# A change to a kernel

A Trainium2 kernel in raw Bass. Each change is traced through the code before it is run; then its result is given, and at the end why.

## The inputs

From the reference program:

~~~python
D_MODEL = 2048
BATCH = 1
SEQ = 256
DEPTH = 2
DEC_BATCH = 8
DEC_SEQ = 1
PAST_LEN = 2048
PAGE_SIZE = 128
N_A_LAYERS = DEPTH // 2
N_B_LAYERS = DEPTH - N_A_LAYERS
RMS_EPS = 1e-6
D_POOL = D_MODEL
POOL_WINDOWS = (2, 4, 8, 16)
N_POOL_GROUPS = len(POOL_WINDOWS)
POOL_GROUP_DIM = D_POOL // N_POOL_GROUPS
POOL_STATE = max(POOL_WINDOWS) - 1
HEAD_DIM = 128
DIL_PATTERNS = ((128, 1), (512, 4), (2048, 16))
N_DIL_GROUPS = len(DIL_PATTERNS)
HEADS_PER_GROUP = D_MODEL // 256
N_KV_HEADS = HEADS_PER_GROUP // 2
KV_DIM = N_KV_HEADS * HEAD_DIM
DIL_BLOCK = 128
MAX_WINDOW = max(w for w, _ in DIL_PATTERNS)
N_MEM = 256
MEM_HEADS = 4
MEM_HEAD_DIM = 128
MEM_DIM = MEM_HEADS * MEM_HEAD_DIM
D_FF = -(-8 * D_MODEL // (3 * 256)) * 256
kernel_name = 'yoco_pool_dilated_mem_decoder_step'
~~~

The reference program's inputs, by name, type and shape:

~~~text
x_prompt: float32 [1, 256, 2048]
x_sample: float32 [8, 1, 2048]
mem_prompt: float32 [1, 256, 2048]
state_pool: float32 [1, 8, 15, 2048]
cache_win_k: float32 [8, 2048, 4, 128]
cache_win_v: float32 [8, 2048, 4, 128]
cache_mem_k: float32 [2, 8, 256, 4, 128]
cache_mem_v: float32 [2, 8, 256, 4, 128]
norm_mix: float32 [2, 2048]
norm_mem_q: float32 [2, 2048]
norm_mem_kv: float32 [2, 2048]
norm_ffn: float32 [2, 2048]
pool_w_in: float32 [1, 2048, 2048]
pool_w_group: float32 [1, 4, 512, 512]
pool_scale: float32 [1, 2048]
pool_w_out: float32 [1, 2048, 2048]
norm_kv: float32 [2048]
w_k_shared: float32 [2048, 512]
w_v_shared: float32 [2048, 512]
dil_w_q: float32 [1, 2048, 3072]
dil_w_o: float32 [1, 1024, 2048]
mem_w_q: float32 [2, 2048, 512]
mem_w_k: float32 [2, 2048, 512]
mem_w_v: float32 [2, 2048, 512]
mem_w_o: float32 [2, 512, 2048]
ffn_w_gate: float32 [2, 2048, 5632]
ffn_w_up: float32 [2, 2048, 5632]
ffn_w_down: float32 [2, 5632, 2048]
norm_final: float32 [2048]
~~~

## The kernel

This version passes the check below. Parts that the changes do not touch are left out, as marked.

~~~python
from contextlib import ExitStack
import numpy as np
import concourse.bass as bass
from concourse import mybir
F32 = mybir.dt.float32
F32R = mybir.dt.float32r
ALU = mybir.AluOpType
ACT = mybir.ActivationFunctionType
AX = mybir.AxisListType
P = 128
D = 2048
DC = D // P
TP = 256
TS = 8
T = TP + TS
FF = 5632
FC = FF // P
MEMD = 512
NH_MEM = 4
KVH = 4
NG = 3
NH = 8
DILS = (1, 4, 16)
PAST = 2048
WIN_KEYS = 128
NST = 15
# ... lines 27 to 46 left out
N0, G0 = {}, {}
_n = _g = 0
for _name, _nb, _ni in PHASES:
    N0[_name], G0[_name] = _n, _g
# ... lines 51 to 59 left out
for _l in range(2):
    CACHED += [((f"mk{_l}", i), s) for i, s in enumerate((9, 10, 5, 9))]
# ... lines 62 to 65 left out
CACHED_SLOT = dict(CACHED)
CACHED_LAND, _c = {}, [0] * 31
for _k, _s in CACHED:
    _c[_s] += 48 if _k[0][0] == "d" else 32 if _k == ("state", 0) else 16
    CACHED_LAND[_k] = _c[_s]
H0 = {"p": 0, "z": 8, "m0": 16, "f0": 21, "dil": 43, "m1": 52, "f1": 57}
GEN = {"memkv0": 0, "mix0": 1, "memq0": 2, "ffn0": 3, "kv": 4, "mix1": 5, "memq1": 6, "ffn1": 7}
E0 = {"m0": 0, "dil": NH_MEM + 2, "m1": NH_MEM + 2 + NH + 2}
# ... lines 74 to 84 stand in the diff
    (y_p, y_s, pool_p, pool_s, wk_p, wv_p, k_s, v_s, mem_k_p, mem_v_p) = o
    ctx = ExitStack()
    with ctx:
        def sb(name, shape, dt=F32):
            return ctx.enter_context(nc.sbuf_tensor(name, shape, dt))
        def sem(name):
            return ctx.enter_context(nc.semaphore(name))
        with nc.sbuf_tensor("whi", [P, NSPLIT, BLK], F32R) as whi:
            pass
        whi_flat = sb("whi_flat", [P, NSPLIT, BLK])
        with nc.sbuf_tensor("wlo", [P, NSPLIT, BLK], F32R) as wlo:
# ... lines 96 to 99 left out
        with nc.sbuf_tensor("xs", [P, DC, 2, T], F32R) as xs:
            pass
        xs_flat = sb("xs_flat", [P, DC * 2 * T])
        with nc.sbuf_tensor("hA", [P, 8, 2, T], F32R) as hA:
            pass
        hA_flat = sb("hA_flat", [P, 8 * 2 * T])
        with nc.sbuf_tensor("hB", [P, 8, 2, T], F32R) as hB:
            pass
        att = sb("att", [P, 16 * T])
        mKT = sb("mKT", [P, 2, NH_MEM, TP])
        mV = sb("mV", [P, 2, 2, MEMD])
        kv_flat = sb("kv_flat", [P, KVH * T + 2 * MEMD])
        KT = kv_flat[:, 0:KVH * T].rearrange("p (h t) -> p h t", h=KVH)
# ... lines 113 to 124 left out
        tmp = sb("tmp", [P, 2360])
# ... lines 126 to 139 left out
        def KTm(b):
            home, at = ((kx, 0), (att, 4 * T), (kx, BLK), (hA_flat, 8 * T))[b // 2]
            return home[:, at + (b % 2) * 1024:at + (b % 2 + 1) * 1024].rearrange("p (h j) -> p h j", h=NH_MEM)
        QzD = att[:, 3168:3936].rearrange("p (g b k h) -> p g b k h", g=NG, b=TS, k=KVH)
        QzM = att[:, 3936:4064].rearrange("p (b h c) -> p b h c", b=TS, h=NH_MEM)
        gateF = tmp[:, 0:2 * T].rearrange("p (m t) -> p m t", m=2)
        siluF = tmp[:, 2 * T:4 * T].rearrange("p (m t) -> p m t", m=2)
        upF = tmp[:, 4 * T:6 * T].rearrange("p (m t) -> p m t", m=2)
# ... lines 148 to 160 stand in the diff
        VT = att[:, 2048:2048 + 4 * T].rearrange("p (h t) -> p h t", h=KVH)
        S = tmp[:, 0:1152]
        def scores_of(h):
            return (kx[:, 3096:3864], xs_flat[:, 7744:8128]) if h == NH - 1 else (S[:, 0:768], S[:, 768:1152])
        Pn = tmp[:, 1152:1536]
        PT = tmp[:, 1552:1936]
        Pm = tmp[:, 0:1024].rearrange("p (a q j) -> p a q j", a=2, q=2)
        PTm = tmp[:, 1024:1536].rearrange("p (k t) -> p k t", k=2)
        PsD = tmp[:, 0:774].rearrange("p (b g j) -> p b g j", b=2, g=NG)
        PsDf = tmp[:, 0:774].rearrange("p (b j) -> p b j", b=2)
        PTzD = tmp[:, 776:1544].rearrange("p (g b k h) -> p g b k h", g=NG, b=TS, k=KVH)
        PTzM = tmp[:, 1808:2064].rearrange("p (k b h c) -> p k b h c", k=2, b=TS, h=NH_MEM)
# ... lines 173 to 180 left out
        acc = ctx.enter_context(nc.psum_tensor("acc", [P, 4, 512], F32))
        ab = ctx.enter_context(nc.psum_tensor("ab", [P, 4, 512], F32))
        ident_in, gains_in, mask_in = sem("ident_in"), sem("gains_in"), sem("mask_in")
        raw_in = [[sem(f"raw_in{i}_{half}") for half in range(2)] for i in range(NSPLIT)]
        hi_ready, lo_ready = sem("hi_ready"), sem("lo_ready")
        half_used = sem("half_used")
        turned = sem("turned")
        acc_free = sem("acc_free")
        high_ready, low_ready = sem("high_ready"), sem("low_ready")
        xs_ready = sem("xs_ready")
        xs_high = sem("xs_high")
        h_ready = sem("h_ready")
        stat_ready, std_ready = sem("stat_ready"), sem("std_ready")
        ones_ready = sem("ones_ready")
        sq_ready, sq_added = sem("sq_ready"), sem("sq_added")
        xhi_ready, rows_summed, diag_ready = sem("xhi_ready"), sem("rows_summed"), sem("diag_ready")
        silu_ready = sem("silu_ready")
        zeros_ready = sem("zeros_ready")
        s_ready, s_free = sem("s_ready"), sem("s_free")
        nb_ready, e_ready, p_ready = sem("nb_ready"), sem("e_ready"), sem("p_ready")
        t_ready, pt_ready = sem("t_ready"), sem("pt_ready")
        o_ready, os_ready = sem("o_ready"), sem("os_ready")
        scored = sem("scored")
        kt_ready, kt_free = sem("kt_ready"), sem("kt_free")
        qz_ready = sem("qz_ready")
        v_used = sem("v_used")
        cached_in = [sem(f"cached_in{i}") for i in range(31)]
        y_ready = sem("y_ready")
        y_out = [sem("y_out0"), sem("y_out1")]
        rms_ready = sem("rms_ready")
        y_stored = sem("y_stored")
        stored = [sem("stored0"), sem("stored1")]
# ... lines 213 to 218 stand in the diff
            def following(eng, which):
                seen[which.name] = seen.get(which.name, 0) + 1
                eng.wait_ge(which, seen[which.name])
            return following
        def kcols(w, k0, nk, c0, nco):
# ... lines 224 to 282 left out
        def load_cached(eng, key):
            kind, i = key
            done = cached_in[CACHED_SLOT[key]]
            if kind == "mem":
                eng.dma_start(cached(key), a["mem_prompt"][0, i * P:(i + 1) * P, :]).then_inc(done, 16)
            elif key == ("x", 0):
                eng.dma_start(cached(key), a["x_prompt"][0, 0:P, :]).then_inc(done, 16)
            elif key == ("x", 1):
                eng.dma_start(cached(key), a["x_prompt"][0, P:2 * P, :]).then_inc(done, 16)
            elif kind == "x":
                eng.dma_start(cached(key), a["x_sample"][:, 0, :].rearrange("b (h c) -> (b h) c", h=2)).then_inc(done, 16)
            elif kind == "state":
                rows = a["state_pool"][0].rearrange("b t c -> (b t) c")
                for j in range(2):
                    eng.dma_start(cached(key, j)[0:TS * NST, :], rows[:, 1024 * j:1024 * (j + 1)]).then_inc(done, 16)
            elif kind[0] == "m":
                src = a["cache_mem_k" if kind[1] == "k" else "cache_mem_v"][int(kind[2]), 2 * i:2 * i + 2]
                eng.dma_start(cached(key).rearrange("p (b k c) -> p b k c", b=2, k=2),
                              src.rearrange("b (k p) h d -> p b k (h d)", p=P)).then_inc(done, 16)
            else:
                src = a["cache_win_k" if kind == "dk" else "cache_win_v"][i].rearrange("t h d -> t (h d)")
                for g, d in enumerate(DILS):
                    rows = src[PAST - WIN_KEYS * d:PAST, :].rearrange("(p q) c -> p q c", q=d)[:, 0, :]
                    eng.dma_start(cached(key, g), rows).then_inc(done, 16)
        def cached_landed(eng, key):
            eng.wait_ge(cached_in[CACHED_SLOT[key]], CACHED_LAND[key])
        def landed(eng, n, half, more=0):
# ... lines 310 to 316 left out
        def output_item(k):
            c, j = divmod(k, 2)
            rows, dst = (P, raw[:, c, :]) if c < 2 else (TS, att[0:TS, 0:D])
# ... lines 320 to 326 left out
        def _(eng):
# ... lines 328 to 354 left out
            def cols(w, k0, nk, c):
# ... lines 356 to 384 left out
            for c in range(3):
                dst, src = (y_p[0, c * P:(c + 1) * P, :], raw[:, c, :]) if c < 2 else (y_s[:, 0, :], att[0:TS, 0:D])
                for k in range(2):
                    eng.wait_ge(y_out[k], c + 1)
                    cols = slice(k * 1024, (k + 1) * 1024)
                    eng.dma_start(dst[:, cols], src[:, cols]).then_inc(y_stored, 16)
            eng.wait_ge(y_stored, 16 * 6)
        @block.scalar
        def _(eng):
# ... lines 394 to 421 left out
            def side_copy(k, out):
                eng.wait_ge(side_turned, k + 1)
                rows, width = out.shape
                nc.scalar.copy(out, ab[0:rows, 0:2, :].rearrange("p b c -> p (b c)")[:, 0:width]).then_inc(side_free, 1)
            def copy_item(g, out, in_):
                eng.wait_ge(acc_free, g)
                nc.scalar.copy(out, in_).then_inc(acc_free, 1)
            def gain_column(gen, m):
                return GAIN["kv"][0] + m if gen == "kv" else GAIN[gen[:-1]][int(gen[-1])] + m
            def squares(gen, j, g):
                q = SQ0[gen]
                eng.wait_ge(acc_free, g + 1)
# ... lines 434 to 436 left out
            def high_tiles(gen, m0, g=None):
                if g is not None:
                    eng.wait_ge(acc_free, g + 1)
                for m in (m0, m0 + 1):
                    c = gain_column(gen, m)
                    nc.scalar.activation(xs[:, m, 0, :], x[:, m, :], ACT.Copy, scale=gains[:, c:c + 1]).then_inc(xs_high, 1)
# ... lines 443 to 485 left out
            def ffn(l):
                for part in range(3):
                    n, g, turns = N0[f"f{l}g{part}"], G0[f"f{l}g{part}"], PARTS[part] // 2
                    def turn(i):
# ... lines 490 to 494 left out
                        eng.wait_ge(acc_free, 2 * i + (g + 1))
# ... lines 496 to 523 left out
            def high_x(gen, m, src, width):
                c = GAIN[gen[:-1]][0 if gen == "memkv0" else int(gen[-1])] + m
                return nc.scalar.activation(xs[:, m, 0, 0:width], src, ACT.Copy, scale=gains[:, c:c + 1]).then_inc(xhi_ready, 1)
# ... lines 527 to 538 left out
            eng.wait_ge(acc_free, G0["xload"] + 1)
            for m in range(DC):
                if m == 8:
                    eng.wait_ge(acc_free, G0["memload2"] + 1)
# ... lines 543 to 557 left out
            eng.wait_ge(std_ready, STAT["mem"] + 1)
# ... lines 559 to 571 left out
            for gi in range(4):
                upto(N0["grp"] + gi + 2)
                for j in range(2):
                    g = G0["grp"] + 2 * gi + j
                    eng.wait_ge(half_used, 2 * (N0["grp"] + gi) + 1 + j)
                    eng.wait_ge(acc_free, g)
# ... lines 578 to 580 left out
                    last.then_inc(acc_free, 1)
            for j in range(8):
                upto(N0["wout"] + 2 * j + 3)
                high_tiles("memq0", 2 * j, G0["wout"] + j)
            memory_queries(0)
            mem_attention(0)
            high_items("ffn0", 0)
            ffn(0)
            for q in range(4):
                upto(N0["f0d2"] + 3 * q + 4)
                for j in range(2):
                    high_tiles("kv", 4 * q + 2 * j, G0["f0d2"] + 2 * q + j)
# ... lines 593 to 601 stand in the diff
                high_tiles("mix1", m)
                if m == 2:
                    upto(N0["dq"] + 1)
            def dil_exp(h):
                c = 2 * (h == NH - 1)
                softmax_exp([(part, part, c + i, 4 + c + i) for i, part in enumerate(scores_of(h))])
            for hp in range(4):
                for j in range(6):
                    upto(N0["dq"] + 6 * hp + j + 2)
                    if hp == 0 and j == 1:
                        side_copy(SIDE["vt"], V.rearrange("p c k -> p (c k)"))
                        side_copy(SIDE["vt"] + 1, Vsm)
# ... lines 614 to 616 left out
            def dil_keys(b):
                if b in (0, 3):
                    eng.wait_ge(s_ready, NH_MEM + (NH - 2 if b == 0 else NH))
# ... lines 620 to 653 left out
            for k in range(1, 6, 2):
# ... lines 655 to 657 left out
                rows, dst, src, r = output_item(k)
                nc.scalar.activation(dst, src, ACT.Copy, scale=r).then_inc(y_out[1], 1)
        @block.tensor
        def _(eng):
# ... lines 662 to 666 left out
            def item_free(g, more=0):
                if g >= 2:
                    eng.wait_ge(acc_free, more + (g - 1))
# ... lines 670 to 675 left out
            def xtile(k, width=T):
                return xs[:, k, 0, 0:width], xs[:, k, 1, 0:width]
            def htile(k, width=T):
# ... lines 679 to 682 left out
            def h_wait(base):
                return lambda k: eng.wait_ge(h_ready, base + k // 2 + 1) if k % 2 == 0 else None
            def pair_item(n, g, nb, tile, ready=None, nmore=0, gmore=0, width=T, after_first=None, halves=None):
                item_free(g, gmore)
                for i in range(nb):
                    for k in range(8):
                        if k % 4 == 0:
                            block_ready(n + i, k // 4, nmore)
                        if ready is not None:
                            ready(8 * i + k)
                        for m in range(2):
                            last = products(acc[:, 2 * (g % 2) + m, 0:width], (n + i) % NSPLIT, k * 256 + m * P,
                                            tile(8 * i + k, width), i == k == 0, i == nb - 1 and k == 7)
                        if k % 4 == 3:
                            last.then_inc(half_used, 1)
                            if halves is not None and 2 * i + k // 4 in halves:
                                halves[2 * i + k // 4]()
                    if i == 0 and after_first is not None:
                        after_first()
            def pair_phase(name, items, nb, tile, ready=None, width=T, after_first=None):
                for j in range(items):
                    pair_item(N0[name] + nb * j, G0[name] + j, nb, tile, ready if j == 0 else None, width=width,
                              after_first=after_first if j == 0 else None)
            def pair_loop(name, turns, items, tile, ready=None):
                with eng.Fori(0, turns) as i:
                    for j in range(items):
                        pair_item(N0[name] + 2 * j, G0[name] + j, 2, tile, ready if j == 0 else None,
                                  nmore=2 * items * i, gmore=items * i)
            def quad_item(n, g, nb, tile, ready, after_first=None):
                for i in range(nb):
                    block_ready(n + i, 1)
                    for m in range(4):
                        if i == 0 and m % 2 == 0:
                            item_free(g + m // 2)
                        for k in range(4):
                            if m == 0 and ready is not None:
                                ready(4 * i + k)
                            last = products(acc[:, 2 * ((g + m // 2) % 2) + m % 2, 0:T], (n + i) % NSPLIT,
# ... lines 721 to 727 stand in the diff
                    s = (n + i) % NSPLIT
                    for k in range(4):
                        if k % 2 == 0:
                            eng.wait_ge(hi_ready, 2 * (n + i) + k // 2 + 1)
                        if ready is not None:
                            ready(4 * i + k)
                        w_hi = whi[:, s, k * 512:(k + 1) * 512]
                        for c in range(2):
                            x_hi, x_lo = (part[:, c * P:(c + 1) * P] for part in (tile or xtile)(4 * i + k))
                            mm(acc[:, 2 * (g % 2) + c, :], x_hi, w_hi, start=i == k == 0, stop=False)
                            mm(acc[:, 2 * (g % 2) + c, :], x_lo, w_hi, start=False, stop=False)
                    for k in range(4):
                        if k % 2 == 0:
                            eng.wait_ge(lo_ready, 2 * (n + i) + k // 2 + 1)
                        w_lo = wlo[:, s, k * 512:(k + 1) * 512]
                        for c in range(2):
                            x_hi = (tile or xtile)(4 * i + k)[0][:, c * P:(c + 1) * P]
# ... lines 745 to 751 stand in the diff
                    eng.wait_ge(side_free, k)
                for rows, j, n, src in parts:
                    last = nc.tensor.transpose(ab[0:rows, j // 4, (j % 4) * P:(j % 4) * P + n],
                                               src, ident[0:src.shape[0], 0:src.shape[0]])
                last.then_inc(side_turned, 1)
            def turn_item(g, parts):
                item_free(g)
                for rows, j, n, src in parts:
                    last = nc.tensor.transpose(acc[0:rows, 2 * (g % 2) + j // 4, (j % 4) * P:(j % 4) * P + n],
                                               src, ident[0:src.shape[0], 0:src.shape[0]])
                last.then_inc(turned, 1)
            def row_statistics(k, d, samples):
                eng.wait_ge(diag_ready, d)
                for c in range(2):
                    last = mm(ab[:, 3, c * P:(c + 1) * P], ones[:, :], sq_flat[:, c * P:(c + 1) * P], start=True, stop=True)
                if samples:
                    last = mm(ab[:, 3, TP:T], ones[:, :], ssq[:, 0, 0:TS], start=True, stop=True)
                last.then_inc(stat_ready, 1)
# ... lines 770 to 781 left out
            def mem_attention(l):
# ... lines 783 to 785 left out
                def scores(h):
                    eng.wait_ge(acc_free, g + h // 2 + 1)
# ... lines 788 to 810 left out
                def turn_keys(b):
                    key = (f"mk{l}", b // 2)
                    cached_landed(eng, key)
                    if b == 4:
                        eng.wait_ge(acc_free, g + 1)
                    elif b:
                        eng.wait_ge(kt_free, k0 + b)
                    rows = cached(key).rearrange("p (b k c) -> p b k c", b=2, k=2)
                    for h in range(NH_MEM):
                        for k in range(2):
                            j = 2 * h + k
                            dst = (ab[:, j // 4] if b < 4 else acc[:, sc + j // 4])[:, (j % 4) * P:(j % 4 + 1) * P]
# ... lines 823 to 839 left out
                def sample_values(q, between=None):
# ... lines 841 to 843 left out
                    for k in range(2):
                        for h in range(NH_MEM):
                            for b in range(4 * q, 4 * q + 4):
                                rows = cached((f"mv{l}", b // 2)).rearrange("p (b k c) -> p b k c", b=2, k=2)
# ... lines 848 to 857 left out
                pair_item(n, g, 2, xtile, xs_wait(f"memq{l}"), after_first=lambda: statistics(STAT[f"memq{l}"]),
                          halves={b: lambda b=b: turn_keys(b) for b in range(4)})
                pair_item(n + 2, g + 1, 2, xtile,
                          halves={0: lambda: (scores(0), scores(1)), 1: lambda: turn_keys(4),
# ... lines 862 to 880 left out
            def dil_scores(h):
                a_, hh, kv = (h // 2) % 2, h % 2, h // 2
                eng.wait_ge(acc_free, G0["dq"] + 3 * (h // 2) + 3)
                if h == 0:
                    eng.wait_ge(side_free, SIDE["vt"] + 2)
# ... lines 886 to 911 left out
            def dil_sample_scores(q):
                eng.wait_ge(acc_free, gk + 8 * q + 8)
# ... lines 914 to 977 left out
                cached_landed(eng, ("mem", c))
                turn_item(g, [(P, m, P, cached(("mem", c))[:, (8 * j + m) * P:(8 * j + m + 1) * P]) for m in range(8)])
            turn_memory(G0["memload0"], 0, 0)
            turn_memory(G0["memload0"] + 1, 0, 1)
            turn_memory(G0["memload1"], 1, 0)
# ... lines 983 to 992 stand in the diff
                side_turn(SIDE["xt"] + i, [(P, m, P, cached(("x", c))[:, (8 * j + m) * P:(8 * j + m + 1) * P]) for m in range(8)])
            def turn_x_samples():
                cached_landed(eng, ("x", 2))
                side_turn(SIDE["xs"], [(P, m, 2 * TS, cached(("x", 2))[:, m * P:(m + 1) * P]) for m in range(8)])
            def turn_state(j):
                cached_landed(eng, ("state", 0))
                side_turn(SIDE["st"] + j, [(P, m, TS * NST, cached(("state", 0), j)[0:TS * NST, m * P:(m + 1) * P])
                                           for m in range(8)])
            value_phase("memv0", None, xs_wait("memkv0"), lambda: row_statistics(STAT["mem"], 1, False))
            pair_item(N0["memk0"], G0["memk0"], 2, xtile, width=TP,
# ... lines 1003 to 1022 stand in the diff
                    turns = PARTS[part] // 2
                    if part == 0:
                        pair_item(N0[g_], G0[g_], 2, xtile, xs_wait(f"ffn{l}"), after_first=lambda: statistics(STAT[f"ffn{l}"]))
                        pair_item(N0[g_] + 2, G0[g_] + 1, 2, xtile)
                        with eng.Fori(1, turns) as i:
                            for j in range(2):
                                pair_item(N0[g_] + 2 * j, G0[g_] + j, 2, xtile, nmore=4 * i, gmore=2 * i)
                    else:
                        pair_loop(g_, turns, 2, xtile)
                    base = H0[f"f{l}"] + sum(PARTS[:part]) // 2
                    if part < 2:
                        pair_loop(d_, 4, 2, htile, h_wait(base))
                    else:
                        for q in range(4):
                            quad_item(N0[d_] + 3 * q, G0[d_] + 2 * q, 3, htile, h_wait(base) if q == 0 else None)
            def mem_layer(l):
                mem_attention(l)
                eng.wait_ge(h_ready, H0[f"m{l}"] + 5)
                for i in range(4):
                    quad_item(N0[f"mo{l}"] + i, G0[f"mo{l}"] + 2 * i, 1, htile, None)
                ffn(l)
            mem_layer(0)
            pair_phase("ksh", 2, 2, xtile, xs_wait("kv"), after_first=lambda: statistics(STAT["kv"]))
            def turn_shared(k, of, g):
                eng.wait_ge(acc_free, g + 2)
# ... lines 1048 to 1057 stand in the diff
                for g in range(NG):
                    n, gi = N0["dq"] + 6 * hp + 2 * g, G0["dq"] + 3 * hp + g
                    first = (lambda hp=hp, g=g: steps[2 * g](2 * hp - 2)) if hp else None
                    pair_item(n, gi, 2, xtile, xs_wait("mix1") if hp == g == 0 else None, after_first=first,
                              halves=values if hp == g == 0 else None)
                    if hp:
# ... lines 1064 to 1066 left out
            pair_phase("do", 8, 1, htile)
            mem_layer(1)
            for k in range(6):
# ... lines 1070 to 1079 left out
                elif k == 3:
                    eng.wait_ge(std_ready, STAT["final"] + 1)
                elif k > 3:
                    eng.wait_ge(y_out[k % 2], 1)
                rows, t0 = (P, c * P) if c < 2 else (TS, TP)
# ... lines 1085 to 1090 left out
        def _(eng):
# ... lines 1092 to 1111 left out
            def rms(k, width=T, cols=0, signal=None):
# ... lines 1113 to 1121 left out
                eng.drain()
            def split_x(gain, m0, width=T):
                def dst(m, part):
# ... lines 1125 to 1127 left out
                eng.drain()
                for m in (m0, m0 + 1):
                    v.scalar_tensor_tensor(out=dst(m, 1), in0=x[:, m, 0:width], scalar=gains[:, gain + m:gain + m + 1],
                                           in1=dst(m, 0).bitcast(F32), op0=ALU.mult, op1=ALU.subtract).then_inc(xs_ready, 1)
            def low_tiles(gen, m0):
                for m in (m0, m0 + 1):
                    c = GAIN["kv"][0] + m if gen == "kv" else GAIN[gen[:-1]][int(gen[-1])] + m
                    eng.wait_ge(xs_high, XS0[gen] + m + 1)
                    v.scalar_tensor_tensor(out=xs[:, m, 1, :], in0=x[:, m, :], scalar=gains[:, c:c + 1],
                                           in1=xs[:, m, 0, :].bitcast(F32), op0=ALU.mult, op1=ALU.subtract).then_inc(xs_ready, 1)
            def add_x(g, m0):
                dst = x[:, m0:m0 + 2, :]
                v.tensor_tensor(dst, banks(g), dst, ALU.add).then_inc(acc_free, 1)
            def final_tiles(m0):
                eng.drain()
# ... lines 1143 to 1146 left out
            def split_h(h, t, src, tn=2):
                v.tensor_copy(h[:, t, 0, :], src)
                eng.drain()
                v.tensor_tensor(h[:, t, 1, :], src, h[:, t, 0, :].bitcast(F32), ALU.subtract).then_inc(h_ready, 1)
            side = ab[:, 0:2, :].rearrange("p b c -> p (b c)")
# ... lines 1152 to 1155 left out
            def memory_turned(g, c, j):
                eng.wait_ge(turned, g + 1)
                v.tensor_copy(memT[:, 8 * j:8 * j + 8, c * P:(c + 1) * P], columns(g)).then_inc(acc_free, 1)
# ... lines 1159 to 1162 left out
            v.tensor_copy(gains[:, :], acc[:, 2 * (G0["xload"] % 2), 0:176]).then_inc(acc_free, 1)
            memory_turned(G0["memload2"], 1, 1)
            eng.drain()
            def low_x(gen, m, src, width):
                c = GAIN[gen[:-1]][0 if gen == "memkv0" else int(gen[-1])] + m
                eng.wait_ge(xhi_ready, 16 * XHI[gen] + m + 1)
                v.scalar_tensor_tensor(out=xs[:, m, 1, 0:width], in0=src, scalar=gains[:, c:c + 1],
                                       in1=xs[:, m, 0, 0:width].bitcast(F32), op0=ALU.mult, op1=ALU.subtract).then_inc(xs_ready, 1)
            def low_memory(m):
                h, k, c = (hA, hB)[m // 8], m % 8, GAIN["memkv"][1] + m
                eng.wait_ge(high_ready, m + 1)
                v.scalar_tensor_tensor(out=h[:, k, 1, 0:TP], in0=memT[:, m, :], scalar=gains[:, c:c + 1],
                                       in1=h[:, k, 0, 0:TP].bitcast(F32), op0=ALU.mult, op1=ALU.subtract).then_inc(low_ready, 1)
            def diagonals(c0):
                eng.wait_ge(rows_summed, 6 if c0 else 2)
                if c0:
                    v.tensor_tensor(ssqc[:, 2:4], ssqc[:, 2:4], ssqc[:, 4:6], ALU.add)
                    eng.drain()
# ... lines 1181 to 1183 left out
            def memory_keys(l, j):
                block_used(N0[f"memk{l}"] + 2 * j + 1)
                g = G0[f"memk{l}"] + j
                v.tensor_tensor(mKT[:, l, 2 * j:2 * j + 2, :], banks(g, TP), twice(R[:, 0:TP]), ALU.mult).then_inc(acc_free, 1)
            def memory_values(l):
                g = G0[f"memv{l}"]
                block_used(N0[f"memv{l}"] + 3)
                for c in range(2):
# ... lines 1192 to 1199 stand in the diff
                v.tensor_copy(x[:, 8 * j:8 * j + 8, c * P:(c + 1) * P], side_columns).then_inc(side_free, 1)
            def x_samples_turned():
                eng.wait_ge(side_turned, SIDE["xs"] + 1)
                v.tensor_copy(x[:, :, TP:T].rearrange("p (h m) b -> p m b h", h=2),
                              side_columns[:, :, 0:2 * TS].rearrange("p m (b h) -> p m b h", h=2)).then_inc(side_free, 1)
            def state_turned(j):
                eng.wait_ge(side_turned, SIDE["st"] + j + 1)
                for q in range(2):
                    w = 2 << (2 * j + q)
                    rows = side_columns[:, 4 * q:4 * q + 4, 0:TS * NST].rearrange("p s (b t) -> p s b t", t=NST)
                    last = v.tensor_reduce(wsum[:, 8 * j + 4 * q:8 * j + 4 * q + 4, :], rows[:, :, :, NST - (w - 1):NST],
                                           AX.X, ALU.add)
                last.then_inc(side_free, 1)
# ... lines 1213 to 1235 left out
            eng.wait_ge(stat_ready, STAT["mem"])
# ... lines 1237 to 1239 left out
            eng.drain()
# ... lines 1241 to 1247 left out
            for m in range(DC):
                low_x("mix0", m, x[:, m, :], T)
                if m in (3, 7, 11):
                    upto(N0["memv1"] + 1 + m // 4)
                if m == 3:
                    memory_keys_staged(0)
            upto(N0["memk1"])
            memory_values(1)
            upto(N0["memk1"] + 2)
            memory_keys(1, 0)
            upto(N0["memk1"] + 3)
# ... lines 1259 to 1266 stand in the diff
                upto(n + 2)
                if j == 0:
                    eng.wait_ge(mask_in, 32)
                    rms(STAT["mix0"])
                if j == 4:
                    eng.wait_ge(stored[1], STORED[1])
# ... lines 1273 to 1277 left out
                v.tensor_tensor(U[:, :, 16:UP], b[:, :, 0:TP], twice(R[:, 0:TP]), ALU.mult)
                v.tensor_tensor(usm, b[:, :, TP:T], twice(R[:, TP:T]), ALU.mult).then_inc(acc_free, 1)
                eng.drain()
# ... lines 1281 to 1283 left out
                for i in range(gi + 1):
                    dst, first = (Ta, Tb)[i % 2], 2 * step - 1
                    v.tensor_tensor(dst[:, :, first:UP], src[:, :, first:UP], src[:, :, first - step:UP - step], ALU.add)
                    eng.drain()
# ... lines 1288 to 1291 left out
                eng.drain()
                pooled = (Tb if src is Ta else Ta)[:, :, 0:T]
                v.scalar_tensor_tensor(out=pooled[:, :, 0:TP], in0=src[:, :, 16:UP], scalar=1.0 / w, in1=U[:, :, 16:UP],
                                       op0=ALU.mult, op1=ALU.subtract)
                v.scalar_tensor_tensor(out=pooled[:, :, TP:T], in0=us2, scalar=1.0 / w, in1=usm, op0=ALU.mult, op1=ALU.subtract)
                eng.drain()
                split_h(hA if j < 4 else hB, slice(2 * j % 8, 2 * j % 8 + 2), pooled)
                eng.drain()
            for gi in range(4):
                upto(N0["grp"] + gi + 2)
                for j in range(2):
                    block_used(N0["grp"] + gi)
                    eng.wait_ge(acc_free, G0["grp"] + 2 * gi + j + 1)
# ... lines 1305 to 1315 stand in the diff
                block_used(n + 1)
                add_x(G0["wout"] + j, 2 * j)
                if j < 7:
                    upto(n + 4)
                low_tiles("memq0", 2 * j)
            def maxima(parts):
                for in_, c, ax in parts:
                    v.tensor_reduce(small[:, c + 8:c + 9], in_, ax, ALU.max)
                eng.drain()
# ... lines 1325 to 1328 left out
            def inverses(c, n=2):
                following(eng, e_ready)
                v.reciprocal(small[:, c + 12:c + 12 + n], small[:, c + 4:c + 4 + n])
                eng.drain()
            def head_out(h, src):
                v.tensor_copy(hA[:, h, 0, 0:TP], src)
                eng.drain()
                v.tensor_tensor(hA[:, h, 1, 0:TP], src, hA[:, h, 0, 0:TP].bitcast(F32), ALU.subtract).then_inc(h_ready, 1)
            def samples_out(bank, heads, q):
                src = bank.rearrange("p (m r) -> p r m", r=32)[:, 0:heads, :]
                dst = [hA[:, 0:heads, part, TP + 4 * q:TP + 4 * q + 4] for part in range(2)]
                v.tensor_copy(dst[0], src)
                eng.drain()
                return v.tensor_tensor(dst[1], src, dst[0].bitcast(F32), ALU.subtract)
            def mem_attention(l):
# ... lines 1344 to 1346 left out
                def queries(j):
                    block_used(n + 2 * j + 1)
                    v.tensor_tensor(qm[:, 2 * j:2 * j + 2, :], banks(g + j), twice(R[:, :]), ALU.mult).then_inc(acc_free, 1)
# ... lines 1350 to 1370 left out
                def samples_turned(q):
                    following(eng, t_ready)
                    cols = ab[:, q, 0:2 * P].rearrange("p (k m r) -> p k m r", k=2, r=32)
                    dst = PTzM.rearrange("p k b h c -> p k b (h c)")
# ... lines 1375 to 1380 left out
                eng.wait_ge(stored[0], STORED[2 if l == 0 else 4])
                eng.wait_ge(stored[1], STORED[3 if l == 0 else 5])
# ... lines 1383 to 1396 left out
                eng.drain()
                v.tensor_copy(QzM.rearrange("p b h c -> p (h c) b")[:, 0:16:NH_MEM + 1, :], qm[:, :, TP:T]).then_inc(qz_ready, 1)
# ... lines 1399 to 1420 left out
                samples_out(ab[:, 1, TP:TP + P], NH_MEM, 1).then_inc(h_ready, 1)
# ... lines 1422 to 1435 left out
            def ffn(l, gen):
                for part in range(3):
                    n, g, turns = N0[f"f{l}g{part}"], G0[f"f{l}g{part}"], PARTS[part] // 2
                    e0 = 22 * l + sum(PARTS[:part]) // 2
                    def turn(i, h, t):
                        first = part == 0 and isinstance(i, int)
# ... lines 1442 to 1446 left out
                        v.tensor_tensor(gateF, banks(g), twice(R[:, :]), ALU.mult).then_inc(acc_free, 1)
# ... lines 1448 to 1451 left out
                        eng.drain()
                        block_used(n + 3, 4 * i)
                        v.tensor_tensor(upF, banks(g + 1), siluF, ALU.mult).then_inc(acc_free, 1)
                        eng.drain()
                        split_h(h, t, upF)
                        eng.drain()
                    upto(n + 1)
                    first = 0
                    if part == 0:
                        turn(0, hA, slice(0, 2))
                        first = 1
# ... lines 1463 to 1466 left out
                    if part < 2:
                        nd, gd = N0[f"f{l}d{part}"], G0[f"f{l}d{part}"]
                        with eng.Fori(0, 4) as i:
                            for j in range(2):
# ... lines 1471 to 1473 left out
                                dst = x[:, bass.ds(4 * i + 2 * j, 2), :]
                                v.tensor_tensor(dst, banks(gd + j), dst, ALU.add).then_inc(acc_free, 1)
                        eng.drain()
                        at[0] = nd + 18
                    else:
                        at[0] = n + 4 * turns + 2
                        nd = N0[f"f{l}d2"]
                        for q in range(4):
# ... lines 1482 to 1489 left out
                            if gen is not None:
# ... lines 1491 to 1493 left out
            n = N0["ksh"]
            for j in range(2):
                upto(n + 2 * j + 2)
                if j == 0:
                    rms(STAT["kv"])
# ... lines 1499 to 1504 stand in the diff
                if j:
                    upto(N0["dq"])
                    for m in range(0, DC // 2, 2):
                        low_tiles("mix1", m)
                        if m == 2:
                            upto(N0["dq"] + 1)
                block_used(N0["vsh"] + 2 * j + 1)
                v.tensor_tensor(VT[:, 2 * j:2 * j + 2, :], banks(G0["vsh"] + j), twice(R[:, :]), ALU.mult).then_inc(acc_free, 1)
            upto(N0["dq"] + 1)
            for m in range(DC // 2, DC, 2):
                low_tiles("mix1", m)
            eng.wait_ge(stored[0], STORED[4])
            eng.wait_ge(stored[1], STORED[5])
            v.memset(QzD, 0.0)
            eng.drain()
            def dil_masked(h):
# ... lines 1521 to 1526 left out
                eng.drain()
# ... lines 1528 to 1531 left out
            def dil_probabilities(h):
# ... lines 1533 to 1537 left out
                eng.drain()
                for (src, w, o_) in ((upper, TP, 0), (lower, P, TP)):
                    v.tensor_tensor(Pn[:, o_:o_ + w], Pn[:, o_:o_ + w], src[:, 2 * w:3 * w], ALU.add)
                eng.drain()
# ... lines 1542 to 1552 left out
            for hp in range(4):
                for j in range(6):
                    n, g = N0["dq"] + 6 * hp + j, G0["dq"] + 3 * hp + j // 2
                    upto(n + 2)
                    if j % 2:
                        block_used(n)
                        dst = qd[:, hp % 2, j // 2]
                        v.tensor_tensor(dst, banks(g), twice(R[:, :]), ALU.mult).then_inc(acc_free, 1)
                        eng.drain()
# ... lines 1562 to 1567 left out
            def dil_samples_probabilities(q):
                inverses(16 + q, 1)
                v.tensor_scalar(PsDf[:, q, :], PsDf[:, q, :], small[:, 28 + q:29 + q], None, ALU.mult).then_inc(p_ready, 1)
                eng.drain()
                v.tensor_reduce(small[:, 8 + q:9 + q], PsD[:, q, :, P], AX.X, ALU.add)
            def dil_samples_turned(q):
                following(eng, t_ready)
                cols = ab[:, 2, 0:3 * P].rearrange("p (g m r) -> p g m r", g=NG, r=32)
                dst = PTzD.rearrange("p g b k h -> p g b (k h)")
# ... lines 1577 to 1593 left out
            eng.drain()
# ... lines 1595 to 1608 left out
            eng.drain()
# ... lines 1610 to 1620 left out
            for k in range(0, 6, 2):
                eng.wait_ge(turned, TURN0["y"] + k + 1)
                rows, dst, src, r = output_item(k)
                v.tensor_scalar(dst, src, r, None, ALU.mult).then_inc(y_out[0], 1)
        @block.gpsimd
        def _(eng):
            gp = nc.gpsimd
            def add_squares(gen):
                q = SQ0[gen]
                for j in range(1, 7 if gen == "final" else 8):
                    eng.wait_ge(sq_ready, 8 * q + j + 1)
                    gp.tensor_tensor(ssq[:, :, :], ssq[:, :, :], sq[:, :, :], ALU.add).then_inc(sq_added, 1)
                    eng.drain()
            def taken(g):
                eng.wait_ge(acc_free, g + 1)
            def load_memory_rows(l):
                eng.wait_ge(half_used, 2 * N0[f"mq{l}"])
                load_cached(eng, (f"mk{l}", 2))
                eng.wait_ge(kt_ready, KT0[f"m{l}"] + 2)
                load_cached(eng, (f"mk{l}", 3))
# ... lines 1641 to 1643 left out
            def load_first_keys(l):
                if l == 0:
                    eng.wait_ge(stored[0], STORED[2])
                    eng.wait_ge(stored[1], STORED[3])
                else:
# ... lines 1649 to 1678 stand in the diff
            eng.dma_start(v_s.rearrange("b t h d -> (b t) (h d)"), Vsm).then_inc(vs_done, 16)
            load_cached(eng, ("dk", 0))
            eng.wait_ge(scored, SC0["m0"] + TS)
            for b in (1, 2):
                load_cached(eng, ("dk", b))
            eng.wait_ge(vs_done, 16)
            for b in range(TS):
                r = 32 * (b % 4)
                dst = Vrep[r:r + NH, b // 4, :]
                src = v_s[b, 0].rearrange("k (o d) -> k o d", o=1).to_broadcast([KVH, 2, P])
                eng.dma_start(dst, src).then_inc(vrep_in, 16)
# ... lines 1690 to 1703 left out
            eng.wait_ge(out_done, 16 * 4)
            eng.wait_ge(stored[0], STORED[4])
            eng.wait_ge(stored[1], STORED[5])
# ... lines 1707 to 1735 left out
~~~

## The check

Each version is built for the chip and then run in the instruction-level simulator with its race detector on. The run must end, and the outputs must be finite and agree with the reference within bounds. A version can fail by a data race, a semaphore race, a deadlock, NaN or inf, wrong values, a read of memory that it has not written, or a refusal by the build. The simulator fills memory that was never written with NaN and refuses most reads of bytes that still belong to an earlier tile.

## Change 1, to the kernel above

~~~diff
--- before.py
+++ after.py
@@ -74,11 +74,11 @@
 SC0 = {"m0": 0, "dil": TS, "m1": 2 * TS}
 VU0 = {"m0": 0, "dil": TS, "m1": 2 * TS}
 KT0 = {"m0": 0, "m1": TS}
-STORED = [16, 16, 48, 48, 64, 64]
+STORED = [64, 64, 128, 128, 192, 192]
 GAINS_IN = 16 * 7
 XHI = {"memkv0": 0, "mix0": 1}
 XS0 = {"memq0": 0, "ffn0": 16, "kv": 32, "mix1": 48, "memq1": 64, "ffn1": 80}
-SIDE = {"xs": 0, "xt": 1, "st": 5, "mk": 7, "ut": 9, "kt": 11, "vt": 13}
+SIDE = {"xs": 0, "xt": 1, "st": 5, "vt": 7}
 SQ0 = {"memq0": 0, "ffn0": 1, "kv": 2, "memq1": 3, "ffn1": 4, "final": 5}
 STAT = {"mem": 1, "mix0": 2, "memq0": 3, "ffn0": 4, "kv": 5, "memq1": 6, "ffn1": 7, "final": 8}
 def trunk(nc, a, o):
@@ -148,13 +148,13 @@
         UP = TP + 16
         U, Ta, Tb = (tmp[:, i * 2 * UP:(i + 1) * 2 * UP].rearrange("p (m t) -> p m t", m=2) for i in range(3))
         wsum = tmp[:, 6 * UP:6 * UP + 128].rearrange("p (m b) -> p m b", m=DC)
-        ut = tmp[:, 6 * UP + 128:6 * UP + 128 + DC * 23].rearrange("p (m t) -> p m t", m=DC)
+        ut = kv_flat[:, 1024:1536].rearrange("p (m t) -> p m t", m=DC)
+        ut_rows = kv_flat[:, 1536:2048]
         usm = tmp[:, 2200:2216].rearrange("p (m b) -> p m b", m=2)
         us2 = tmp[:, 2216:2232].rearrange("p (m b) -> p m b", m=2)
         invc = tmp[:, 2232:2296].rearrange("p (g t) -> p g t", g=4)
         stage = att[:, 0:1024]
         stage2 = att[:, 1024:2048]
-        stage_m = tmp[:, 0:1024]
         stage_u = kv_flat[:, 0:1024]
         zF = xs_flat[:, 0:16 * T].rearrange("p (j m t) -> p j m t", j=8, m=2)
         gain_rows = att[:, 2048:2304]
@@ -213,6 +213,7 @@
         out_done = sem("out_done")
         side_turned, side_free = sem("side_turned"), sem("side_free")
         vs_done = sem("vs_done")
+        rows_staged = sem("rows_staged")
         vrep_in = sem("vrep_in")
         def counter():
             seen = {}
@@ -593,9 +594,7 @@
             upto(N0["ksh"] + 2)
             root(STAT["kv"])
             upto(N0["vsh"] + 3)
-            side_copy(SIDE["kt"], stage)
             upto(N0["dq"])
-            side_copy(SIDE["kt"] + 1, stage2[0:TS, 0:MEMD])
             for m in range(0, DC, 2):
                 if m % 8 == 0:
                     eng.wait_ge(half_used, 2 * (N0["vsh"] + 3 + m // 8))
@@ -721,7 +720,7 @@
                                             k * 512 + m * P, tile(4 * i + k), i == k == 0, i == nb - 1 and k == 3)
                         if m % 2 == 1:
                             last.then_inc(half_used, 1)
-            def value_phase(name, tile, ready, after):
+            def value_phase(name, tile, ready, after=None):
                 n, g = N0[name], G0[name]
                 item_free(g)
                 for i in range(4):
@@ -745,7 +744,7 @@
                             last = mm(acc[:, 2 * (g % 2) + c, :], x_hi, w_lo, start=False, stop=i == 3 and k == 3)
                         if k % 2 == 1:
                             last.then_inc(half_used, 1)
-                    if i == 0:
+                    if i == 0 and after is not None:
                         after()
             def side_turn(k, parts):
                 if k:
@@ -983,10 +982,6 @@
             eng.wait_ge(gains_in, GAINS_IN)
             turn_item(G0["xload"], [(P, 0, P, gain_rows[:, 0:P]), (P, 1, 48, gain_rows[0:48, P:2 * P])])
             turn_memory(G0["memload2"], 1, 1)
-            def turn_memory_keys(l):
-                eng.wait_ge(acc_free, G0[f"memk{l}"] + 2)
-                side_turn(SIDE["mk"] + l, [(P, 4 * c + h, P, mKT[:, l, h, c * P:(c + 1) * P])
-                                           for c in range(2) for h in range(NH_MEM)])
             def turn_x(i):
                 c, j = divmod(i, 2)
                 cached_landed(eng, ("x", c))
@@ -1003,20 +998,16 @@
                       halves={0: lambda: turn_x_samples(), 1: lambda: turn_x(0), 2: lambda: turn_x(1), 3: lambda: turn_x(2)})
             pair_item(N0["memk0"] + 2, G0["memk0"] + 1, 2, xtile, width=TP,
                       halves={0: lambda: turn_x(3), 1: lambda: turn_state(0), 2: lambda: turn_state(1)})
-            value_phase("memv1", htile, lambda k: eng.wait_ge(low_ready, k + 1), lambda: turn_memory_keys(0))
+            value_phase("memv1", htile, lambda k: eng.wait_ge(low_ready, k + 1))
             pair_phase("memk1", 2, 2, htile, width=TP)
             pair_item(N0["win"], G0["win"], 2, xtile, xs_wait("mix0"),
-                      after_first=lambda: row_statistics(STAT["mix0"], 2, True), halves={0: lambda: turn_memory_keys(1)})
+                      after_first=lambda: row_statistics(STAT["mix0"], 2, True))
             for j in range(1, 8):
                 pair_item(N0["win"] + 2 * j, G0["win"] + j, 2, xtile)
             for gi in range(4):
                 quad_item(N0["grp"] + gi, G0["grp"] + 2 * gi, 1, lambda k, gi=gi: htile(4 * gi + k), h_wait(2 * gi))
-            def new_rows(j):
-                return [(23, m, P, ut[:, 8 * j + m, :]) for m in range(8)]
             for j in range(8):
-                pair_item(N0["wout"] + 2 * j, G0["wout"] + j, 2, htile, h_wait(H0["z"]) if j == 0 else None,
-                          halves={0: lambda: side_turn(SIDE["ut"], new_rows(0)), 1: lambda: side_turn(SIDE["ut"] + 1, new_rows(1))}
-                          if j == 0 else None)
+                pair_item(N0["wout"] + 2 * j, G0["wout"] + j, 2, htile, h_wait(H0["z"]) if j == 0 else None)
             def ffn(l):
                 for part in range(3):
                     g_, d_ = f"f{l}g{part}", f"f{l}d{part}"
@@ -1048,10 +1039,9 @@
                 side_turn(SIDE[k], [(P, 4 * c + h, P, of[:, h, c * P:(c + 1) * P]) for c in range(2) for h in range(KVH)])
             def turn_shared_samples(k, of):
                 side_turn(SIDE[k] + 1, [(TS, h, P, of[:, h, TP:T]) for h in range(KVH)])
-            keys = {0: lambda: turn_shared("kt", KT, G0["ksh"]), 1: lambda: turn_shared_samples("kt", KT)}
             values = {0: lambda: turn_shared("vt", VT, G0["vsh"]), 2: lambda: turn_shared_samples("vt", VT)}
             pair_item(N0["vsh"], G0["vsh"], 2, xtile)
-            pair_item(N0["vsh"] + 2, G0["vsh"] + 1, 2, xtile, halves=keys)
+            pair_item(N0["vsh"] + 2, G0["vsh"] + 1, 2, xtile)
             steps = [lambda h: dil_scores(h), lambda h: dil_scores(h + 1), lambda h: dil_turn(h), lambda h: dil_out(h),
                      lambda h: dil_turn(h + 1), lambda h: dil_out(h + 1)]
             for hp in range(4):
@@ -1192,8 +1182,7 @@
                     last = v.tensor_scalar(mV[:, l, c, :], acc[:, 2 * (g % 2) + c, :], Rc[:, c:c + 1], None, ALU.mult)
                 last.then_inc(acc_free, 1)
             def memory_keys_staged(l):
-                eng.wait_ge(side_turned, SIDE["mk"] + l + 1)
-                v.tensor_copy((stage_u, stage2)[l], side).then_inc(side_free, 1)
+                v.transpose((stage_u, stage2)[l], mKT[:, l].rearrange("p h t -> p (h t)")).then_inc(rows_staged, 1)
             def x_turned(i):
                 c, j = divmod(i, 2)
                 eng.wait_ge(side_turned, SIDE["xt"] + i + 1)
@@ -1259,8 +1248,10 @@
             v.memset(tmp[:, 0:6 * UP], 0.0)
             upto(N0["win"])
             memory_keys(1, 1)
+            eng.drain()
+            memory_keys_staged(1)
             upto(N0["win"] + 1)
-            memory_keys_staged(1)
+            v.memset(kv_flat[:, 1024:1536], 0.0)
             eng.drain()
             for j in range(8):
                 n, g = N0["win"] + 2 * j, G0["win"] + j
@@ -1305,11 +1296,7 @@
                     h, t = (hA, 4 * gi + 2 * j) if gi < 2 else (hB, 4 * gi + 2 * j - 8)
                     split_h(h, slice(t, t + 2), zF[:, 2 * gi + j])
             eng.drain()
-            eng.wait_ge(stored[0], STORED[0])
-            for j in range(2):
-                eng.wait_ge(side_turned, SIDE["ut"] + j + 1)
-                v.tensor_copy((stage_m, stage_u)[j][0:23, :],
-                              ab[0:23, 0:2, :].rearrange("p b c -> p (b c)")).then_inc(side_free, 1)
+            v.transpose(ut_rows, kv_flat[:, 1024:1536]).then_inc(rows_staged, 1)
             for j in range(8):
                 n = N0["wout"] + 2 * j
                 upto(n + 3)
@@ -1499,6 +1486,9 @@
                 upto(n + 2 * j + 3)
                 block_used(n + 2 * j + 1)
                 v.tensor_tensor(KT[:, 2 * j:2 * j + 2, :], banks(G0["ksh"] + j), twice(R[:, :]), ALU.mult).then_inc(acc_free, 1)
+            eng.drain()
+            v.transpose(stage, KT[:, :, 0:TP]).then_inc(rows_staged, 1)
+            v.transpose(stage2[:, 0:KVH * 32], KT[:, :, T - 32:T]).then_inc(rows_staged, 1)
             v.memset(Vrep, 0.0)
             for j in range(2):
                 upto(N0["vsh"] + 2 * j + 3)
@@ -1649,30 +1639,35 @@
                     eng.wait_ge(half_used, 2 * N0["do"] + 1)
                 for i in range(2):
                     load_cached(eng, (f"mk{l}", i))
-            eng.wait_ge(side_free, SIDE["mk"] + 1)
-            eng.dma_start(mem_v_p[0, 0].rearrange("(c p) h d -> p c (h d)", p=P), mV[:, 0, :, :]).then_inc(out_done, 16)
-            eng.dma_start(mem_k_p[0, 0].rearrange("(c p) h d -> p c (h d)", p=P),
-                          stage_u.rearrange("p (c k) -> p c k", c=2)).then_inc(stored[0], 16)
-            eng.wait_ge(side_free, SIDE["mk"] + 2)
-            eng.dma_start(mem_v_p[1, 0].rearrange("(c p) h d -> p c (h d)", p=P), mV[:, 1, :, :]).then_inc(out_done, 16)
-            eng.dma_start(mem_k_p[1, 0].rearrange("(c p) h d -> p c (h d)", p=P),
-                          stage2.rearrange("p (c k) -> p c k", c=2)).then_inc(stored[1], 16)
-            for j in range(2):
-                eng.wait_ge(side_free, SIDE["ut"] + j + 1)
-                src, cols = (stage_m, stage_u)[j], slice(1024 * j, 1024 * (j + 1))
-                eng.dma_start(pool_p[0, 0, :, cols], src[0:NST, :]).then_inc(stored[j], 16)
-                eng.dma_start(pool_s[0, :, NST - 1, cols], src[NST:NST + TS, :]).then_inc(stored[j], 16)
+            def quadrant(rows, j, first=0, n=32):
+                return rows[32 * j + first:32 * j + first + n, :]
+            def store_keys(dst, rows, done):
+                for j in range(4):
+                    eng.dma_start(dst[:, :, 32 * j:32 * j + 32].rearrange("(b t) h d -> t h b d", t=32),
+                                  quadrant(rows, j).rearrange("t (h b d) -> t h b d", h=4, d=32)).then_inc(done, 16)
+            for l in range(2):
+                eng.wait_ge(rows_staged, l + 1)
+                store_keys(mem_k_p[l, 0], (stage_u, stage2)[l], stored[l])
+                eng.dma_start(mem_v_p[l, 0].rearrange("(c p) h d -> p c (h d)", p=P), mV[:, l, :, :]).then_inc(out_done, 16)
+            eng.wait_ge(rows_staged, 3)
+            for j in range(4):
+                src = [quadrant(ut_rows, j, r, n).rearrange("t (m d) -> t m d", d=32) for r, n in ((0, NST), (NST, TS))]
+                dst = [rows.rearrange("t (m d) -> t m d", d=P)[:, :, 32 * j:32 * j + 32]
+                       for rows in (pool_p[0, 0], pool_s[0, :, NST - 1, :])]
+                for k in range(2):
+                    eng.dma_start(dst[k], src[k]).then_inc(stored[j % 2], 16)
             eng.dma_start(pool_s[0, :, 0:NST - 1, :], a["state_pool"][0, :, 1:NST, :]).then_inc(out_done, 16)
             load_first_keys(0)
             add_squares("memq0")
             load_memory_rows(0)
             add_squares("ffn0")
             add_squares("kv")
-            eng.wait_ge(side_free, SIDE["kt"] + 1)
-            eng.dma_start(wk_p[0].rearrange("(c p) h d -> p c (h d)", p=P),
-                          stage.rearrange("p (c k) -> p c k", c=2)).then_inc(stored[0], 16)
-            eng.wait_ge(side_free, SIDE["kt"] + 2)
-            eng.dma_start(k_s.rearrange("b t h d -> (b t) (h d)"), stage2[0:TS, 0:MEMD]).then_inc(stored[1], 16)
+            eng.wait_ge(rows_staged, 4)
+            store_keys(wk_p[0], stage, stored[0])
+            eng.wait_ge(rows_staged, 5)
+            for j in range(4):
+                eng.dma_start(k_s[:, 0, :, 32 * j:32 * j + 32],
+                              quadrant(stage2, j, 32 - TS, TS)[:, 0:KVH * 32].rearrange("b (h d) -> b h d", h=KVH)).then_inc(stored[1], 16)
             eng.wait_ge(side_free, SIDE["vt"] + 1)
             eng.dma_start(wv_p[0].rearrange("(c p) h d -> p c (h d)", p=P), V[:, :, :]).then_inc(out_done, 16)
             eng.wait_ge(side_free, SIDE["vt"] + 2)
~~~

### Trace

1. The hunks, in order.
 - `STORED` becomes [64, 64, 128, 128, 192, 192]; `SIDE` loses mk, ut and kt, and vt moves from 13 to 7.
 - `ut` moves to `kv_flat[:, 1024:1536]`, with 16 columns of 32; `ut_rows` is `kv_flat[:, 1536:2048]`; `stage_m` goes.
 - A semaphore `rows_staged` is added.
 - ScalarE loses the two kt `side_copy` calls.
 - `value_phase` takes an optional `after`.
 - TensorE loses the mk, ut and kt turns.
 - VectorE gets `v.transpose` into `stage_u`, `stage2`, `ut_rows`, `stage` and `stage2[:, 0:128]`, plus a memset of `ut`. It loses the waits on `side_turned` and on `stored[0]` at `STORED[0]`.
 - GpSimd stores each row set by quadrants and waits on `rows_staged`.

2. What does the VectorE transpose produce? The Trainium skill states that it transposes 32×32 blocks independently, not a full 128×128. For `mKT[:, l]`, column h·256+32b+i and partition 32a+d go to row 32a+i, column h·256+32b+d. `store_keys` takes rows 32j..32j+31, splits "(h b d)" with h=4, d=32, hence b=8, and writes `dst[:, :, 32*j:32*j+32]` with token 32b+t. For j=1, row 33, column 256+64+5: token 65, head 1, dim 37. The source block holds dim 32+5, head 1, token 64+1. They agree.

3. Pool rows: `ut` column 32m+t, partition 32a+d, goes to row 32a+t, column 32m+d. The stores take rows 32j+0..14 and 32j+15..22, and write feature 128m+32j+d. At j=3, m=15, d=31 that is 2047. Shapes are [15,16,32] and [8,16,32] on both sides. Columns 23..31 would not be covered by the 23 columns of new rows, but `v.memset(kv_flat[:, 1024:1536], 0.0)` and the following drain precede the win loop. The `ut` writes themselves are left out.

4. Shared keys: the second transpose reads `KT[:, :, T - 32:T]`, tokens 232..263, so samples 256..263 are rows 24..31 of each quadrant. `quadrant(stage2, j, 32 - TS, TS)` starts at 32j+24 and takes 8 rows. Each head fills 32 columns, 128 in all, which matches `KVH * 32`.

5. Is a transpose with a [P,4,256] input and a [P,1024] output accepted? Both have 1024 elements per partition, and 256 and 32 are multiples of 32, so no block straddles a head. All operands are fp32 in SBUF, starting at partition 0. The Trainium skill does not say whether the builder demands equal ranks; this remains a small open risk.

6. Semaphore totals. `stored[0]`: mk0 gives 4·16=64; pool j=0,2 with two DMAs each adds 64, to 128; wk adds 64, to 192. `stored[1]` follows the same totals with mk1, j=1,3 and k_s. Could a wait at 64 be met by later increments? The pool DMAs issue only after `rows_staged` 3, which VectorE signals after its own `stored[1]` wait at j==4. The waits at 128 precede the `rows_staged` 4 that releases wk. Every wait therefore asks for the sum of all issued DMAs.

7. `SIDE`: xs 0, xt 1–4, st 5–6, vt 7–8. TensorE's turn 7 waits `side_free` ≥ 7, given by VectorE's seven increments. ScalarE waits for `side_turned` 8 and 9 and brings `side_free` to 9, which `dil_scores` wants as `SIDE["vt"] + 2`. The chain is contiguous.

8. `hB` is released before `att` is allocated, so `stage2` = `att[:, 1024:2048]` probably covers `hB` tiles 1–3, which memk1 reads. The mk1 transpose now comes earlier and lost its `side_turned` wait. Can TensorE still be reading? `memory_keys(1, 1)` calls `block_used(N0["memk1"] + 3)`, the last block of memk1, before the new drain and transpose. The helper's body is left out, but its name and use before reading that bank mean that block is finished. The new owner writes `hB` only from j==4, behind `stored[1]` ≥ 64.

9. `stage_u` was formerly overwritten by pool rows behind the removed `stored[0]` wait. Now `ut` and `ut_rows` lie beyond column 1024, so no overwrite occurs. `KT` in ksh writes `kv_flat[:, 0:1056]` after `mem_attention(0)` waited for 128 on both semaphores; that also covers `ut_rows` and the part of `KT` over `ut`. `load_first_keys(0)` waits for the same two totals.

10. Does the mk0 transpose see finished `mKT[:, 0]`? Its producer lies among left-out lines, and the printed path has `low_x` for four tiles and an `upto` before it. The removed TensorE turn waited `acc_free` of memk0 +2, and VectorE itself increments that, so the write precedes in program order. A drain immediately before is not printed; the lines between cannot be checked.

11. The shared-key transposes write `att[:, 0:1152]` earlier than ScalarE did. Earlier `hB` reads by ffn0's down product precede ksh on TensorE, and `block_used(n + 2 * j + 1)` shows ksh finished. A drain comes before the transposes. `VT` begins at 2048 and is disjoint. Later users wait for `STORED[4]` and `STORED[5]` before `QzD`.

12. Banks `ab[:, 0:2]`: after `state_turned`, `turn_keys(0)` in layer 0 has no direct `side_free` wait. It comes after `xs_wait("memq0")`, whose `low_tiles` increments follow `state_turned` on VectorE's FIFO. The vt turn is behind `acc_free` of vsh +2, given by VectorE after mem attention. No bank is shared without an order.

13. Deadlock: GpSimd waits `rows_staged` 1..5 in VectorE's own order. VectorE waits `STORED[1]` after signalling 2, waits 128 after signalling 3, and waits 192 after signalling 5. `mV[:, l]` is written before each key signal, as `memory_values(1)` precedes `memory_keys(1, 1)`. No cycle forms.

14. Weighing: layouts, counts and lifetimes agree. The riskiest access is the earlier `stage2` write over `hB`, closed by `block_used(N0[f"memk{l}"] + 2 * j + 1)`. Remaining doubts are the mixed-rank transpose and the unseen lines before `memory_keys_staged(0)`. The forecast is a pass.

Verdict before the run: it passes the check (chance of passing: 77 in 100).

### Result

The version failed with a data race.

~~~text
RaceCondition: Single-core race (core 0)
READ(mKT) without proper synchronization with prior op WRITE(mKT) which is DVE instruction #76, but this READ is only synchronized with DVE instructions through #66.
Prior Instruction I-13849 : DVE TensorTensor wait:S[half_used]>=16 out=[dt.float32@mKT_set+512:[[2048, 128], [1, 512]]] in=[dt.float32@acc_set+1024:[[2048, 128], [512, 2], [1, 256]], dt.float32@R_set:[[264, 128], [0, 2], [1, 256]]] op=AluOpType.mult  update:S[acc_free]++1
Current Instruction I-13870 : DVE StreamTranspose out=[dt.float32@kv_flat_set:[[2080, 128], [1, 1024]]] in=[dt.float32@mKT_set:[[2048, 128], [1, 1024]]]  update:S[rows_staged]++1
~~~

## Trying a fix

Step 10 names this missing drain. DVE #76 writes `mKT` from offset 512, heads 2 and 3 of layer 0; the I-13870 transpose reads all 1024 columns, synchronized only through #66. The repair drains before `memory_keys_staged(0)`; the other new transposes already follow printed drains.

~~~diff
--- before.py
+++ after.py
@@ -1240,4 +1240,5 @@
                     upto(N0["memv1"] + 1 + m // 4)
                 if m == 3:
+                    eng.drain()
                     memory_keys_staged(0)
             upto(N0["memk1"])
~~~

The drain completes both halves of layer 0's `mKT`, and the earlier `mV` writes, before `rows_staged` can release the stores. It adds no semaphore count, storage or cross-engine wait. The reported race should go. The first fault may have hidden another: the transpose of the strided `KT[:, :, 0:TP]` into a flat output, or an ownership conflict in left-out lines. The printed layouts and counts agree, so a pass is more likely than not. Chance of passing: 77 in 100.

The patched version passed the check.

The run confirms that `eng.drain()` before `memory_keys_staged(0)` removes the reported race and that no second fault hid behind it under this check; the patched version was not run on a chip. The patch cures the fault and keeps every part of the change. It only makes the transpose wait until the earlier VectorE work has finished. The forecast on layer 0's `mV` writes rests on left-out lines.

## Why change 1 failed

The deciding rule is in the message and the Trainium skill: issue order on VectorE does not make a same-engine read after write safe, and a drain waits for the engine to go idle.

Before the change VectorE did not read `mKT` there. TensorE's `turn_memory_keys` waited on `acc_free` at `G0["memk0"] + 2`, and VectorE waited on `side_turned` before copying from `ab`. The change deletes both waits.

On a chip the harm is unclear (not run). The skill measured stale reads between consecutive ops and says one intervening DVE op removed them. Here four `low_x` ops likely stand between, but those measurements do not cover this transpose.

The trace in hindsight. Step 10 asked the right question and answered only half of it: "VectorE itself increments that, so the write precedes in program order." That sentence is true, but program order is not completion order, and the forecast let the one stand for the other. It even noted that no drain is printed, and step 14 carried the doubt only as unseen lines. Step 14 also named the wrong access as the riskiest: the `stage2` write over `hB` was not reported, and the layer 0 read of `mKT` was.

The printed code gave the warning. `memory_keys_staged` holds no drain, `low_x` holds none, and of the two calls of `memory_keys_staged` the diff puts a drain only before the one for layer 1. The write for layer 0 stands in omitted lines, so this supported a forecast rather than a proof. The patched version passed with the one drain added at the layer 0 call, so the mixed-rank transpose that step 5 doubted is accepted as well.

Step 13 says `mV[:, l]` precedes each key signal, yet its reason covers only l = 1; layer 0's write is not printed. The recounted totals of 64, 128 and 192, the seven `side_free` increments and the transposed indices hold.

To carry over. When a VectorE op starts reading directly what VectorE wrote, in place of a round trip through TensorE, list the deleted semaphore waits and find a drain or wait that replaces them at every call. Program order on VectorE does not replace them.
